# Output projection: block sums of the merged activations moved out of the weight feed into a side generator that stages them in DRAM

A Trainium2 kernel in Tile, reviewed for correctness before it was run.

## The reference

~~~python
import jax, jax.numpy as jnp
from jax import lax
import numpy as np
D_MODEL = 1024
BATCH = 1
SEQ = 2048
DEPTH = 1
HEAD_A = 64
N_HEADS_A = 8
C_A = N_HEADS_A * HEAD_A
R_DECAY = 64
R_ICLR = 64
R_VRES = 32
GN_EPS = HEAD_A * 1e-5
C_B = 512
CONV_W = 3
C_C = 512
POOL_WINDOWS = (2, 4, 8, 16)
N_POOL_GROUPS = 4
G_C = C_C // N_POOL_GROUPS
N_BRANCH = 3
BRANCH_W = 512
NORM_EPS = 1e-6
N_RWKV_IN = 4 * C_A + R_DECAY + R_ICLR
N_CONV_IN = 4 * C_B
N_POOL_IN = 2 * C_C
N_GATE_IN = N_BRANCH * D_MODEL
N_IN = N_RWKV_IN + N_CONV_IN + N_POOL_IN + N_GATE_IN
kernel_name = 'hybrid_rwkv7_shortconv_pool_gated_parallel'
def rms_norm(x, g):
    xf = x.astype(jnp.float32)
    y = xf * lax.rsqrt(jnp.mean(xf * xf, axis=-1, keepdims=True) + NORM_EPS)
    return (y * g.astype(jnp.float32)).astype(x.dtype)
def token_shift(p, mu):
    p_prev = jnp.pad(p, ((0, 0), (1, 0), (0, 0)))[:, :-1]
    return p + (p_prev - p) * mu
def _rwkv7_step(state, inp):
    r_t, w_t, k_t, v_t, a_t, b_t = inp
    sa = jnp.einsum('bhvk,bhk->bhv', state, a_t)
    state = (state * w_t[:, :, None, :] + sa[..., None] * b_t[:, :, None, :]
             + v_t[..., None] * k_t[:, :, None, :])
    y_t = jnp.einsum('bhvk,bhk->bhv', state, r_t)
    return state, y_t
def rwkv7_branch(p_rwkv, w0, w_up, a0, a_up, k_k, k_a, r_k, gn_w, gn_b, v_first, vres):
    bsz, slen, _ = p_rwkv.shape
    dt = p_rwkv.dtype
    f32 = jnp.float32
    r, k, v, z, wd, ad = jnp.split(
        p_rwkv, [C_A, 2 * C_A, 3 * C_A, 4 * C_A, 4 * C_A + R_DECAY], axis=-1)
    w = -jax.nn.softplus(-(w0 + jnp.tanh(wd) @ w_up).astype(f32)) - 0.5
    v_layer = v
    if vres is not None:
        vd, v0, v_up = vres
        v = v + (v_first - v) * jax.nn.sigmoid(v0 + vd @ v_up)
    a = jax.nn.sigmoid(a0 + ad @ a_up)
    heads = lambda t: t.reshape(bsz, slen, N_HEADS_A, HEAD_A).astype(f32)
    kk = heads(k * k_k)
    kk = kk / jnp.maximum(jnp.sqrt(jnp.sum(kk * kk, axis=-1, keepdims=True)), 1e-12)
    k = k * (1 + (a - 1) * k_a)
    rh, kh, vh, ah = heads(r), heads(k), heads(v), heads(a)
    decay = heads(jnp.exp(-jnp.exp(w)))
    seq_major = lambda t: jnp.transpose(t, (1, 0, 2, 3))
    state0 = jnp.zeros((bsz, N_HEADS_A, HEAD_A, HEAD_A), f32)
    _, y = lax.scan(_rwkv7_step, state0,
                    (seq_major(rh), seq_major(decay), seq_major(kh), seq_major(vh),
                     seq_major(-kk), seq_major(kk * ah)))
    y = jnp.transpose(y, (1, 0, 2, 3))
    mean = jnp.mean(y, axis=-1, keepdims=True)
    var = jnp.mean(jnp.square(y - mean), axis=-1, keepdims=True)
    y = ((y - mean) * lax.rsqrt(var + GN_EPS)).reshape(bsz, slen, C_A)
    y = y * gn_w.astype(f32) + gn_b.astype(f32)
    bonus = jnp.sum(rh * kh * r_k.astype(f32), axis=-1, keepdims=True) * vh
    y = y + bonus.reshape(bsz, slen, C_A)
    out = y.astype(dt) * jax.nn.silu(z)
    return out, v_layer
def short_conv_branch(p_conv, conv_w):
    b, c, u, z = jnp.split(p_conv, 4, axis=-1)
    cu = c * u
    y = lax.conv_general_dilated(
        cu, conv_w[:, None, :], window_strides=(1,), padding=[(CONV_W - 1, 0)],
        dimension_numbers=('NWC', 'WIO', 'NWC'), feature_group_count=C_B)
    return b * y * jax.nn.silu(z)
def pool_branch(p_pool, pool_w, pool_scale):
    u, z = jnp.split(p_pool, 2, axis=-1)
    bsz, slen, _ = u.shape
    f32 = jnp.float32
    ug = u.reshape(bsz, slen, N_POOL_GROUPS, G_C).astype(f32)
    csum = jnp.cumsum(ug, axis=1)
    t = jnp.arange(1, slen + 1, dtype=f32)
    outs = []
    for gi, win in enumerate(POOL_WINDOWS):
        cg = csum[:, :, gi]
        prev = jnp.pad(cg, ((0, 0), (win, 0), (0, 0)))[:, :slen]
        cnt = jnp.minimum(t, float(win))[None, :, None]
        outs.append((cg - prev) / cnt - ug[:, :, gi])
    pooled = jnp.stack(outs, axis=2)
    mixed = jnp.einsum('bsgc,gcd->bsgd', pooled, pool_w.astype(f32)).reshape(bsz, slen, C_C)
    return (mixed * pool_scale.astype(f32)).astype(u.dtype) * jax.nn.silu(z)
def setup_inputs(seed: int = 0) -> dict:
    key = jax.random.key(seed)
    ks = iter(jax.random.split(key, 32))
    nrm = lambda shape, scale: scale * jax.random.normal(next(ks), shape, jnp.float32)
    uni = lambda shape, lo, hi: jax.random.uniform(next(ks), shape, jnp.float32, lo, hi)
    L = DEPTH
    Lv = DEPTH - 1
    return {
        'x': nrm((BATCH, SEQ, D_MODEL), 1.0),
        'pre_norm_w': 1.0 + nrm((L, D_MODEL), 0.1),
        'post_norm_w': 1.0 + nrm((L, D_MODEL), 0.1),
        'w_in': nrm((L, D_MODEL, N_IN), D_MODEL ** -0.5),
        'mu_shift': uni((L, N_RWKV_IN), 0.0, 1.0),
        'rwkv_w0': uni((L, C_A), -6.0, -1.0),
        'rwkv_w_up': nrm((L, R_DECAY, C_A), 0.1 * R_DECAY ** -0.5),
        'rwkv_a0': nrm((L, C_A), 0.1),
        'rwkv_a_up': nrm((L, R_ICLR, C_A), R_ICLR ** -0.5),
        'rwkv_k_k': 0.85 + nrm((L, C_A), 0.05),
        'rwkv_k_a': 1.0 + nrm((L, C_A), 0.05),
        'rwkv_r_k': nrm((L, N_HEADS_A, HEAD_A), 0.1),
        'rwkv_gn_w': 1.0 + nrm((L, C_A), 0.1),
        'rwkv_gn_b': nrm((L, C_A), 0.02),
        'vres_down': nrm((Lv, D_MODEL, R_VRES), D_MODEL ** -0.5),
        'vres_mu': uni((Lv, R_VRES), 0.0, 1.0),
        'vres_v0': nrm((Lv, C_A), 0.1),
        'vres_up': nrm((Lv, R_VRES, C_A), R_VRES ** -0.5),
        'conv_w': nrm((L, CONV_W, C_B), CONV_W ** -0.5),
        'pool_w': nrm((L, N_POOL_GROUPS, G_C, G_C), G_C ** -0.5),
        'pool_scale': 1.0 + nrm((L, C_C), 0.1),
        'w_branch': nrm((L, N_BRANCH, BRANCH_W, D_MODEL), BRANCH_W ** -0.5),
        'w_out': nrm((L, D_MODEL, D_MODEL), D_MODEL ** -0.5),
    }
def reference(x, pre_norm_w, post_norm_w, w_in, mu_shift, rwkv_w0, rwkv_w_up, rwkv_a0,
              rwkv_a_up, rwkv_k_k, rwkv_k_a, rwkv_r_k, rwkv_gn_w, rwkv_gn_b, vres_down,
              vres_mu, vres_v0, vres_up, conv_w, pool_w, pool_scale, w_branch, w_out):
    bsz, slen, _ = x.shape
    v_first = None
    for l in range(DEPTH):
        h = rms_norm(x, pre_norm_w[l])
        if l == 0:
            w_cat = w_in[l]
        else:
            w_cat = jnp.concatenate([w_in[l], vres_down[l - 1]], axis=1)
        p = h @ w_cat
        p_rwkv, p_conv, p_pool, p_gate = jnp.split(
            p[..., :N_IN],
            [N_RWKV_IN, N_RWKV_IN + N_CONV_IN, N_RWKV_IN + N_CONV_IN + N_POOL_IN], axis=-1)
        p_rwkv = token_shift(p_rwkv, mu_shift[l])
        if l == 0:
            vres = None
        else:
            vres = (token_shift(p[..., N_IN:], vres_mu[l - 1]), vres_v0[l - 1], vres_up[l - 1])
        y_a, v_layer = rwkv7_branch(p_rwkv, rwkv_w0[l], rwkv_w_up[l], rwkv_a0[l], rwkv_a_up[l],
                                    rwkv_k_k[l], rwkv_k_a[l], rwkv_r_k[l], rwkv_gn_w[l],
                                    rwkv_gn_b[l], v_first, vres)
        if l == 0:
            v_first = v_layer
        y_b = short_conv_branch(p_conv, conv_w[l])
        y_c = pool_branch(p_pool, pool_w[l], pool_scale[l])
        ys = jnp.stack([y_a, y_b, y_c], axis=0)
        proj = jnp.einsum('nbsc,ncd->nbsd', ys, w_branch[l])
        gates = jax.nn.sigmoid(p_gate.reshape(bsz, slen, N_BRANCH, D_MODEL))
        merged = jnp.einsum('bsnd,nbsd->bsd', gates, proj)
        out = merged @ w_out[l]
        x = x + rms_norm(out, post_norm_w[l])
    return x
_drawn_inputs = setup_inputs
def setup_inputs(seed=0):
    import zlib
    import numpy as np
    out = dict(_drawn_inputs(seed))
    spreads = {}
    factors = {'rwkv_w_up': 33.002, 'rwkv_a0': 4.165, 'rwkv_k_k': 8.262, 'rwkv_gn_b': 7.843}
    for name, (base, spread) in spreads.items():
        noise = np.random.default_rng([zlib.crc32(name.encode()), seed]).standard_normal(out[name].shape)
        drawn = base * np.exp(spread * noise) if base else spread * noise
        out[name] = __import__('jax').numpy.asarray(drawn.astype(out[name].dtype))
    for name, factor in factors.items():
        out[name] = (out[name] * factor).astype(out[name].dtype)
    return out
~~~

## The kernel before

This version passed the check below.

Parts that the change does not touch are left out, as marked.

~~~python
import math
from contextlib import ExitStack
import concourse.bass as bass
import concourse.tile as tile
from concourse import mybir
from concourse.masks import make_identity
from concourse._compat import with_exitstack
F32 = mybir.dt.float32
F32R = mybir.dt.float32r
BF16 = mybir.dt.bfloat16
AF = mybir.ActivationFunctionType
ALU = mybir.AluOpType
AX = mybir.AxisListType
PSUM = bass.MemoryType.PSUM
P = 128
D = 1024
T = 2048
TH = 1024
BLK = 512
HK = 4
OPS = ("B11", "T1", "T2", "B21", "B22", "T3", "T4")
NB = TH // BLK
KT = D // P
C_A = 512
NCT = 4
N_RWKV = 4 * C_A + 128
OFF_CONV = N_RWKV
OFF_POOL = OFF_CONV + 4 * 512
OFF_GATE = OFF_POOL + 2 * 512
GN_EPS = 64 * 1e-5
NORM_EPS = 1e-6
WINDOWS = (2, 4, 8, 16)
DECAY = math.exp(-0.5)
V_MU = 0
V_W0 = 17
V_A0 = 21
V_KK = 25
V_KA = 29
V_RK = 33
V_GNW = 37
V_GNB = 41
V_CONV = 45
V_PS = 57
V_N = 61
@with_exitstack
def trunk_kernel(ctx, tc, x, pre_norm_w, post_norm_w, w_in, mu_shift, rwkv_w0, rwkv_w_up,
                 rwkv_a0, rwkv_a_up, rwkv_k_k, rwkv_k_a, rwkv_r_k, rwkv_gn_w, rwkv_gn_b,
                 conv_w, pool_w, pool_scale, w_branch, w_out, out):
    nc = tc.nc
    pe, act, dve, pool, sp = nc.tensor, nc.scalar, nc.vector, nc.gpsimd, nc.sync
    xT = x[0]
    outT = out[0]
    w_in = w_in[0]
    w_branch = w_branch[0]
    w_out = w_out[0]
    pool_w = pool_w[0]
    cst = ctx.enter_context(tc.tile_pool(name="cst", bufs=1))
    hp_ = ctx.enter_context(tc.tile_pool(name="hT", bufs=7))
    wp = ctx.enter_context(tc.tile_pool(name="wp", bufs=3))
    wk = ctx.enter_context(tc.tile_pool(name="wk", bufs=8))
    xp = ctx.enter_context(tc.tile_pool(name="xp", bufs=3))
    rp = ctx.enter_context(tc.tile_pool(name="rp", bufs=1))
    ps = ctx.enter_context(tc.tile_pool(name="ps", bufs=4, space=PSUM))
    rD = tc.dram_tile([P, NCT, T], F32, name="rD")
    kD = tc.dram_tile([P, NCT, T], F32, name="kD")
    vD = tc.dram_tile([P, NCT, T], F32, name="vD")
    zD = tc.dram_tile([P, NCT, T], F32, name="zD")
    loraD = [tc.dram_tile([P, NCT, T], F32, name=f"lora{n}D") for n in range(2)]
    yD = [tc.dram_tile([P, NCT, T], F32, name=f"yD{n}") for n in range(3)]
    pD = tc.dram_tile([P, NCT, T], F32, name="pD")
    gD = [tc.dram_tile([KT, P, T], F32, name=f"gD{n}") for n in range(3)]
    mD = tc.dram_tile([P, KT, T], F32, name="mD")
    hD = {o: tc.dram_tile([P, HK, BLK], F32, name=f"hD{o}") for o in OPS}
    wD = {o: tc.dram_tile([P, HK, BLK], F32, name=f"wD{o}") for o in OPS if o[0] == "T"}
    hR = {(0, 0): hD["B11"], (1, 0): hD["B21"], (1, 1): hD["B22"],
          (0, 1): tc.dram_tile([P, HK, BLK], F32, name="hDB12")}
    def chain_bank():
        return ps.tile([P, BLK], F32, tag="ch", name="ch", bufs=2)
    def mm_bank():
        return ps.tile([P, BLK], F32, tag="mm", name="mm", bufs=2)
    def rk_bank():
        return ps.tile([P, BLK], F32, tag="rk", name="rk")
    def work(name):
        return wk.tile([P, BLK + 16], F32, tag="wk", name=name)
    def bc(ap, axis, n):
        u = ap.unsqueeze(axis)
        shape = list(u.shape)
        shape[axis] = n
        return u.to_broadcast(shape)
    def half_of(h):
        return slice(h * 64, h * 64 + 64)
    last_x, last_lo = [None], [None]
    def load_x(j, n):
        tag = ("XA", "BK", "G", "BKs")[n % 4]
        xt = rp.tile([P, D], F32, tag=tag, name="xt", bufs=2 if tag == "XA" else None)
        last_x[0] = sp.dma_start(xt, xT[j * P:(j + 1) * P, :]).ins
        return xt
    ident = cst.tile([P, P], F32, name="ident")
    make_identity(nc, ident)
    junk = cst.tile([P, BLK], BF16, name="junk")
    mhalf = cst.tile([P, 8], F32, name="mhalf")
    pool.memset(mhalf, -0.5)
    x0 = [load_x(0, 0), load_x(4, 1)]
    prow = rp.tile([KT, P], F32, tag="sb", name="prow")
    sp.dma_start(prow, pre_norm_w[0].rearrange("(n p) -> n p", p=P))
    x0 += [load_x(1, 2), load_x(5, 3)]
    pvec = cst.tile([P, KT], F32, name="pvec")
    vec = cst.tile([P, V_N], F32, name="vec")
    def vcol(c):
        return vec[:, c:c + 1]
    def wsplit(src):
        hi = wp.tile([P, HK, P], F32R, tag="wh", name="wh", bufs=4)
        act.copy(hi, src)
        lo = wp.tile([P, HK, P], F32R, tag="wl", name="wl", bufs=4)
        pool.tensor_tensor(lo, src, hi.bitcast(F32), ALU.subtract)
        return hi, lo
    def raw_piece(src):
        w = wp.tile([P, HK, P], F32, tag="ws", name="ws", bufs=6)
        sp.dma_start(w, src)
        return w
    def w_block(w, q, c):
        return w[q * BLK:(q + 1) * BLK, c:c + P].rearrange("(k p) n -> p k n", p=P)
    LEAD = (5, 3, 2)
    feed, fed, ready = [], [0, 0, 0], []
    def supply(ahead=0):
        for stage, lead in enumerate(LEAD):
            while fed[stage] < min(len(feed), taken[0] + ahead + lead):
                f = feed[fed[stage]][stage]
                fed[stage] += 1
                w = f() if f else None
                if stage == 2:
                    ready.append(w)
    def take():
        supply(1)
        taken[0] += 1
        return ready.pop(0)
    taken = [0]
    def product(bank, wt, op, start, stop=True):
        (hi, lo), (th, tl) = wt, op[:2]
        for k in range(HK):
            pe.matmul(bank, hi[:, k, :], th[k], start=start and k == 0, stop=False, skip_group_check=True)
            pe.matmul(bank, hi[:, k, :], tl[k], start=False, stop=False, skip_group_check=True)
            pe.matmul(bank, lo[:, k, :], th[k], start=False, stop=stop and k == HK - 1, skip_group_check=True)
    sums = [pool]
    tail = [None]
    class Pair:
        def __init__(self, ops, blocks, sink):
            self.ops, self.blocks, self.sink = ops, blocks, sink
            self.w = {}
            w = self.w
            def load(*ns):
                def f():
                    for n in ns:
                        w[n] = raw_piece(self.blocks()[n])
                return f
            def add(o, a, b, op):
                def f():
                    if o == "s":
                        w[o] = wp.tile([P, HK, P], F32, tag="s", name="s", bufs=1)
                    sums[0].tensor_tensor(w[o], w[a], w[b], op)
                return f
            def split(n):
                return lambda: wsplit(w[n])
            self.feed = [(load(0), None, split(0)),
                         (load(2, 3), add(2, 2, 3, ALU.add), split(2)),
                         (None, add("s", 2, 0, ALU.subtract), split("s")),
                         (load(1), None, split(1)),
                         (None, add(2, 1, "s", ALU.subtract), split(2)),
                         (None, add(0, 3, "s", ALU.subtract), split(0))]
            self.last = (None, None, split(3))
            self.early = 2
        def run(self):
            ops, sink = self.ops(), self.sink
            ch = chain_bank()
            product(ch, take(), ops["B11"], True)
            yield
            p1 = work("p1")
            act.copy(p1[:, 16:], ch)
            bb = mm_bank()
            product(bb, take(), ops["T1"], True)
            yield
            p5 = work("p5")
            act.copy(p5[:, 16:], bb)
            yield from flush()
            product(ch, take(), ops["T2"], False)
            yield
            u2 = work("u2")
            act.copy(u2[:, 16:], ch)
            b2 = mm_bank()
            product(b2, take(), ops["B21"], True)
            yield
            dve.tensor_tensor(p1[:, 16:], p1[:, 16:], b2, ALU.add)
            sink(0, 0, p1[:, 16:], p1)
            product(bb, take(), ops["B22"], False)
            yield
            dve.tensor_tensor(u2[:, 16:], u2[:, 16:], bb, ALU.add)
            sink(0, 1, u2[:, 16:], u2)
            product(ch, take(), ops["T3"], False)
            yield
            dve.tensor_tensor(p5[:, 16:], p5[:, 16:], ch, ALU.add)
            sink(1, 1, p5[:, 16:], p5)
            def last():
                product(ch, take(), ops["T4"], False)
                yield
                sink(1, 0, ch, None)
            tail[0] = last
    def flush():
        if tail[0]:
            last, tail[0] = tail[0], None
            yield from last()
    def in_pair(ops, c1, c2, sink):
        return Pair(ops, lambda: [w_block(w_in, q, c) for c in (c1, c2) for q in range(2)], sink)
    class Other:
        last, early = None, 0
        def __init__(self, blocks, body):
            def entry(src):
                got = []
                return (lambda: got.append(raw_piece(src)), None, lambda: wsplit(got[0]))
            self.feed, self.body = [entry(b) for b in blocks], body
        def run(self):
            yield from flush()
            yield from self.body()
    def single(ops, c, sink):
        def body():
            h = ops()
            a1, a2 = take(), take()
            ba, bb = mm_bank(), mm_bank()
# ... lines 228 to 230 left out
            act.copy(p1[:, 16:], ba)
            product(bb, a1, h["T1"], True, False)
            yield
            product(ba, a2, h["B21"], False)
            yield
            first = sink(0, ba)
            product(bb, a2, h["B22"], False)
            yield
            dve.tensor_tensor(p1[:, 16:], p1[:, 16:], bb, ALU.add)
            second = sink(1, p1[:, 16:])
            up = take()
            yield from first(up)
            yield from second(up)
        return Other([w_block(w_in, q, c) for q in range(2)], body)
    turn = [False]
    stores, puts = [[], []], []
    def store(dst, src):
        stores[1].append((dst, src))
    def put_off(f):
        puts.append(f)
    def after_product():
        for dst, src in stores.pop(0):
            sp.dma_start(dst, src)
        stores.append([])
        if puts:
            puts.pop(0)()
    def new_op(o):
        hi = hp_.tile([P, HK, BLK], F32R, tag="hh", name=f"h{o}")
        lo = hp_.tile([P, HK, BLK], F32, tag="hl", name=f"l{o}")
        return [hi[:, k, :] for k in range(HK)], [lo[:, k, :].bitcast(F32R) for k in range(HK)]
    def spare_op(o):
        hi = rp.tile([P, HK, BLK], F32R, tag="G", name=f"h{o}")
        lo = [rp.tile([P, 2, BLK], F32R, tag="XA", name=f"l{o}", bufs=2) for _ in range(2)]
        return [hi[:, k, :] for k in range(HK)], [lo[k // 2][:, k % 2, :] for k in range(HK)]
    def land(op, srcs, raw=None):
        raw = raw or [t.bitcast(F32) for t in op[1]]
        for t, src in zip(raw, srcs):
            sp.dma_start(t, src)
        return (*op, raw)
    def fill(op):
        for hi, lo, raw in zip(*op):
            act.copy(hi, raw)
            dve.tensor_tensor(lo, raw, hi.bitcast(F32), ALU.subtract)
    def plan(steps):
        for n in range(max(steps) + 1):
# ... lines 276 to 278 left out
    def normalise(xs, dg=None):
        ss = xp.tile([P, 4], F32, tag="ss", name="ss")
# ... lines 281 to 286 left out
    def transposed(xt, q, o, dg=None):
        bank = rk_bank()
        for k in range(HK):
            ks = slice(k * P, (k + 1) * P)
            if dg is None:
                pe.transpose(bank[:, ks], xt[:, ks], ident)
            else:
                pe.matmul(bank[:, ks], xt[:, ks], dg, start=True, stop=True)
        dve.tensor_tensor(o.rearrange("p (k t) -> p k t", k=HK), bank.rearrange("p (k t) -> p k t", k=HK),
                          bc(pvec[:, q * HK:(q + 1) * HK], 2, P), ALU.mult)
    LO = [pool if c == "p" else dve for c in "pdpdppddddd"]
    def first_ops(x0):
        ops = {o: (hp_.tile([P, HK, BLK], F32R, tag="hh", name=f"h{o}"),
                   hp_.tile([P, HK, BLK], F32R, tag="hl", name=f"l{o}")) for o in OPS}
        xs = dict(zip((0, 4, 1, 5), x0))
        pps = rk_bank()
        pe.transpose(pps[:, :KT], prow, ident[0:KT, 0:KT])
        dve.tensor_copy(pvec, pps[:, :KT])
        tiles, diag = {}, {}
        def fetch(j):
            for b in range(2):
                jj = j + 4 * b
                xt = xs[jj] if jj in xs else load_x(jj, 2 * j + b)
                tiles[j, b] = [xt[:, q * BLK:(q + 1) * BLK] for q in range(2)]
                dg = diag[j, b] = rp.tile([P, P], F32, tag=("sa", "sc")[b], name="dg")
                normalise(tiles[j, b], dg)
        fetch(0)
        for j in range(4):
            B = {}
# ... lines 316 to 367 left out
    def stage_sums(block, dst):
        for k in range(2 * HK):
            k, cs = k // 2, slice(k % 2 * 256, k % 2 * 256 + 256)
            B = {}
# ... lines 372 to 402 left out
    def rwkv_pair(half, h, c):
        later = []
        def sink(e, b, val, _):
            if (e, b) == (1, 1):
                later.append(val)
# ... lines 408 to 412 left out
    def rwkv_single(half, h, c):
        up = []
        def load_up():
            up.append(wp.tile([P, HK, P], F32, tag="ws", name="up", bufs=6))
            for n, w in enumerate((rwkv_w_up, rwkv_a_up)):
                sp.dma_start(up[0][half_of(n)], w[0].rearrange("k (i n) -> k i n", i=NCT))
        def sink(b, val):
            t0 = half * TH + b * BLK
            sh = rwkv_cols(half, c, b, val)
            th, tl = [wk.tile([P, BLK + 16], F32R, tag="wk", name=t)[:, :BLK] for t in ("th", "tl")]
# ... lines 423 to 443 left out
    def el(name):
        return rp.tile([P, 8, 65], F32, tag="e", name=name, bufs=11)
# ... lines 446 to 458 left out
    def both(f):
        for h in range(2):
            f(h, half_of(h))
    def quarters(bank, src):
        for a in range(2 * NCT):
            both(lambda h, hs: pe.matmul(bank[hs, a * 64:a * 64 + 64], src[hs, a], ident[hs, hs], start=True, stop=True))
    def group_head(g):
# ... lines 466 to 482 left out
        S = el("S")
        dve.tensor_tensor_scan(flat(S), smask, flat(sw), 0.0, ALU.mult, ALU.add)
        rs = rp.tile([P, 8], F32, tag="rs", name="rs", bufs=2)
# ... lines 486 to 488 left out
        EG, EN = el("EG"), el("EN")
# ... lines 490 to 496 left out
        BK = rp.tile([P, 2, 2 * NCT, 64], F32, tag="BK", name="BK")
# ... lines 498 to 500 left out
        XA = rp.tile([P, 2 * NCT, 2, 64], F32, tag="XA", name="XA", bufs=2)
# ... lines 502 to 506 left out
    def group_tail(g, by, v):
        t0 = g * P
        m = rp.tile([P, 3, 8], F32, tag="gst", name="gst")
# ... lines 510 to 546 left out
    def rwkv_group(g, head, before, following):
        r, v, EG, rs, BK, XA = head
        after, got = [None], [None]
        def step(n=1, begin=False):
            if begin and following is not None:
                after[0] = group_head(following)
# ... lines 553 to 560 left out
        G = rp.tile([P, 2, 2, 2 * NCT, 64], F32, tag="G", name="G")
        vt = rp.tile([P, 2 * NCT, 64], F32, tag="vt", name="vt")
# ... lines 563 to 579 left out
        BKs = rp.tile([P, 2, 2 * NCT, 64], F32, tag="BKs", name="BKs")
# ... lines 581 to 592 left out
        NBt = rp.tile([P, 16, 16], F32, tag="BK", name="NB")
# ... lines 594 to 601 left out
        Tt = rp.tile([P, 8, 16], F32, tag="sa", name="Tt")
        tmp = rp.tile([P, 8, 16], F32, tag="sb", name="Ttmp")
# ... lines 604 to 621 left out
        Td = rp.tile([P, 2 * NCT, 64], F32, tag="BK", name="Td")
# ... lines 623 to 632 left out
        X = rp.tile([P, 2 * NCT, 32], F32, tag="sb", name="X")
# ... lines 634 to 642 left out
        T1 = rp.tile([P, 2 * NCT, 32], F32, tag="sc", name="T1")
# ... lines 644 to 650 left out
        M1 = rp.tile([P, 2 * NCT, 32], F32, tag="sb", name="M1")
# ... lines 652 to 667 left out
        for c in range(2):
            SV, SN = state[c], state[1 - c]
# ... lines 670 to 678 left out
            R = rp.tile([P, NCT, 64], F32, tag="sa", name="R")
# ... lines 680 to 683 left out
            U = rp.tile([P, NCT, 64], F32, tag="sc", name="U")
# ... lines 685 to 696 left out
            for i in range(NCT):
# ... lines 698 to 701 left out
                both(lambda h, hs: pe.matmul(by[hs, ys], XA[hs, a, 1], SV[hs, i], start=False, stop=False,
                                             skip_group_check=True))
                both(lambda h, hs: pe.matmul(by[hs, ys], G[hs, 0, 1, a], U[hs, i], start=False, stop=True,
                                             skip_group_check=True))
            yield from step()
        for _ in before:
            yield
        if after[0] is not None:
            got[0] = yield from after[0]
            yield
        return got[0], group_tail(g, by, v)
    def silu2(val):
        t = work("silu")[:, :BLK]
        act.activation(t, val, AF.Tanh, scale=0.5)
        dve.scalar_tensor_tensor(t, t, 1.0, val, ALU.add, ALU.mult)
        return t
    def conv_tile(half, h, i):
        def col(n):
            return OFF_CONV + n * 512 + i * P
        got, ys = {}, {}
        def conv(e, b, val, _):
            got[e, b] = val
            for b in range(NB):
                if b in ys or (0, b) not in got or (1, b) not in got or (b == 1 and 0 not in ys):
                    continue
                c, u = got[0, b], got[1, b]
                cu = work("cu")
                dve.tensor_copy(cu[:, 0:2], cvc[:, i, :])
                dve.tensor_tensor(cu[:, 2:BLK + 2], c, u, ALU.mult)
                dve.tensor_copy(cvc[:, i, :], cu[:, BLK:BLK + 2])
                act.activation(c, cu[:, 2:BLK + 2], AF.Copy, scale=qcv[:, 8 + i:9 + i])
                dve.scalar_tensor_tensor(c, cu[:, 1:BLK + 1], qcv[:, 4 + i:5 + i], c, ALU.mult, ALU.add)
                dve.scalar_tensor_tensor(c, cu[:, 0:BLK], qcv[:, i:i + 1], c, ALU.mult, ALU.add)
                ys[b] = c
        done = []
        def gated(e, b, val, _):
            dve.tensor_tensor(ys[b], ys[b], silu2(val) if e else val, ALU.mult)
            done.append(b)
            if done.count(b) == 2:
                t0 = half * TH + b * BLK
                store(yD[1][:, i, t0:t0 + BLK], ys[b])
        return [in_pair(h, col(1), col(2), conv), in_pair(h, col(0), col(3), gated)]
    def pool_tile(half, h, i):
        w = WINDOWS[i]
        def sink(e, b, val, u):
            t0 = half * TH + b * BLK
            if e:
                store(yD[2][:, i, t0:t0 + BLK], silu2(val))
                return
            dve.tensor_copy(u[:, 0:16], plc[:, i, :])
# ... lines 752 to 754 left out
            while step < w:
                o = bufs[n % 2]
                x0 = 2 * step - 1
                dve.tensor_tensor(o[:, x0:], cur[:, x0:], cur[:, x0 - step:BLK + 16 - step], ALU.add)
                cur = o
                step *= 2
# ... lines 761 to 763 left out
            if half == 0 and b == 0:
                cnt = xp.tile([P, 16], F32, tag="cnt", name="cnt", bufs=1)
# ... lines 766 to 768 left out
                dve.tensor_tensor(pl[:, 0:16], cur[:, 16:32], cnt, ALU.mult)
                dve.tensor_tensor(pl[:, 0:16], pl[:, 0:16], u[:, 16:32], ALU.subtract)
                o = 16
            dve.scalar_tensor_tensor(pl[:, o:BLK], cur[:, 16 + o:], 1.0 / w, u[:, 16 + o:], ALU.mult, ALU.subtract)
            store(pD[:, i, t0:t0 + BLK], pl[:, :BLK])
        return in_pair(h, OFF_POOL + i * P, OFF_POOL + 512 + i * P, sink)
    def mix_pooled(half):
        for i in range(NCT):
            pw = work("pw")[:, :P]
            sp.dma_start(pw, pool_w[i])
            for b in range(NB):
                t0 = half * TH + b * BLK
                pl, z = work("pl")[:, :BLK], work("z")[:, :BLK]
                sp.dma_start(pl, pD[:, i, t0:t0 + BLK])
                sp.dma_start(z, yD[2][:, i, t0:t0 + BLK])
                yield
                if b == 0:
                    pwh = wp.tile([P, P], F32R, tag="pwh", name="pwh", bufs=1)
                    act.copy(pwh, pw)
                    pwl = wp.tile([P, P], F32R, tag="pwl", name="pwl", bufs=1)
                    pool.tensor_tensor(pwl, pw, pwh.bitcast(F32), ALU.subtract)
                ph = wk.tile([P, BLK + 16], F32R, tag="wk", name="ph")[:, :BLK]
                act.copy(ph, pl)
                pr = pl.bitcast(F32R)
                dve.tensor_tensor(pr, pl, ph.bitcast(F32), ALU.subtract)
                yield
                bk = rk_bank()
                pe.matmul(bk, pwh, ph, start=True, stop=False)
                pe.matmul(bk, pwh, pr, start=False, stop=False)
                pe.matmul(bk, pwl, ph, start=False, stop=True)
                dve.scalar_tensor_tensor(z, bk, qps[:, i:i + 1], z, ALU.mult, ALU.mult)
                store(yD[2][:, i, t0:t0 + BLK], z)
                yield
    def gate_pair(half, h, n, d):
        def sink(e, b, val, tile_):
            t = work("gate")[:, :BLK] if tile_ is None else val
            act.activation(t, val, AF.Tanh, scale=0.5)
            t0 = half * TH + b * BLK
            store(gD[n][d + e, :, t0:t0 + BLK], t)
        return in_pair(h, OFF_GATE + n * D + d * P, OFF_GATE + n * D + (d + 1) * P, sink)
    def y_blocks(half, n, b):
        t0 = half * TH + b * BLK
        return [yD[n][:, i, t0:t0 + BLK] for i in range(NCT)]
    def more(name):
        return flat(el(name))
    gate_order = [(half, d, n) for half in range(2) for d in range(KT) for n in (1, 2, 0)]
    gate_next = []
    def gates():
        while gate_order and len(gate_next) < 2:
            half, d, n = gate_order.pop(0)
            gs = []
            for b in range(NB):
                t0 = half * TH + b * BLK
                gt = work("g")
                sp.dma_start(gt[:, :BLK], gD[n][d, :, t0:t0 + BLK])
                gs.append(gt[:, :BLK])
            gate_next.append(gs)
        return gate_next.pop(0)
    def merge_tile(half, ys, d):
        def body():
            acc = [None] * NB
            for n in (1, 2, 0):
                gs = gates()
                w = take()
                turn[0] = not turn[0]
                for b in range(NB):
                    bank = mm_bank() if turn[0] else chain_bank()
                    product(bank, w, ys[n, b], True)
                    yield
                    dve.scalar_tensor_tensor(gs[b], gs[b], 1.0, bank, ALU.add, ALU.mult)
                    if acc[b] is None:
                        acc[b] = gs[b]
                    else:
                        pool.tensor_tensor(acc[b], acc[b], gs[b], ALU.add)
            for b in range(NB):
                t0 = half * TH + b * BLK
                store(mD[:, d, t0:t0 + BLK], acc[b])
        return Other([w_block(w_branch[n], 0, d * P) for n in (1, 2, 0)], body)
    def wo_block(q, b, k, cs):
        r0 = q * BLK + k * P
        return w_out[r0:r0 + P, b * BLK + cs.start:b * BLK + cs.stop]
    def wo_blocks(o):
        if o[0] == "T":
            return [wD[o][:, k, :] for k in range(HK)]
        return [wo_block(int(o[1]) - 1, int(o[2]) - 1, k, slice(0, BLK)) for k in range(HK)]
    def out_pair(ops, post, j):
        xs, vals, ss = {}, {}, {}
        def begin():
            for e in range(2):
                ss[e] = xp.tile([P, 4], F32, tag="ss", name="so")
                for b in range(2):
                    xs[e, b] = more("xr")
                    sp.dma_start(xs[e, b], xT[(j + e) * P:(j + e + 1) * P, b * BLK:(b + 1) * BLK])
        def sink(e, b, val, _):
            vals[e, b] = val
            act.activation(junk, val, AF.Square, accum_out=ss[e][:, b:b + 1])
            if (e, 1 - b) not in vals:
                return
            rstd(ss[e])
            for b in range(2):
                es = slice(b * BLK, (b + 1) * BLK)
                val = vals[e, b]
                o = val if (e, b) != (1, 0) else work("o")[:, :BLK]
                def last(b=b, val=val, o=o, es=es):
                    dve.scalar_tensor_tensor(o, val, ss[e][:, 3:4], post[0][:, es], ALU.mult, ALU.mult)
                    dve.tensor_tensor(xs[e, b], xs[e, b], o, ALU.add)
                    store(outT[(j + e) * P:(j + e + 1) * P, es], xs[e, b])
                if (e, b) == (1, 0):
                    last()
                else:
                    put_off(last)
        def m_block(q, e):
            return mD[:, q * HK:(q + 1) * HK, (j + e) * P:(j + e + 1) * P]
        job = Pair(ops, lambda: [m_block(q, e) for e in range(2) for q in range(2)], sink)
        job.begin = begin
        return job
    class Side:
        def __init__(self, gen, rate):
            self.gen, self.rate = gen, rate
            self.credit = self.pause = 0.0
            self.done = False
        def advance(self):
            self.credit += self.rate
            while self.credit >= self.pause and not self.done:
                self.credit -= self.pause
                try:
                    n = next(self.gen)
                    self.pause = 1 if n is None else n
                except StopIteration:
                    self.done = True
        def finish(self):
            for _ in self.gen:
                pass
            self.done = True
    ops = first_ops(x0)
    vrow = rp.tile([P, P], F32, tag="sa", name="vrow")
    pool.memset(vrow, 0.0)
    for col, n, src in ((V_MU, 17, mu_shift[0]), (V_W0, 4, rwkv_w0[0]),
                        (V_A0, 4, rwkv_a0[0]), (V_KK, 4, rwkv_k_k[0]), (V_KA, 4, rwkv_k_a[0]),
                        (V_RK, 4, rwkv_r_k[0].rearrange("h d -> (h d)")), (V_GNW, 4, rwkv_gn_w[0]),
                        (V_GNB, 4, rwkv_gn_b[0]), (V_CONV, 12, conv_w[0].rearrange("j c -> (j c)")),
                        (V_PS, 4, pool_scale[0])):
        sp.dma_start(vrow[col:col + n, :], src.rearrange("(n p) -> n p", p=P))
    vps = rk_bank()
    pe.transpose(vps[:, :P], vrow, ident)
    dve.tensor_copy(vec, vps[:, :V_N])
    dvec = cst.tile([P, 61], F32, name="dvec")
    used = [0]
    def derived(c, n, s1, s2):
        t = dvec[:, used[0]:used[0] + n]
        used[0] += n
        dve.tensor_scalar(t, vec[:, c:c + n], s1, s2, ALU.mult, ALU.add)
        return t
    omu = derived(V_MU, 17, -1.0, 1.0)
# ... lines 923 to 931 left out
    blockones = cst.tile([P, P], F32, name="blockones")
# ... lines 933 to 935 left out
    gmask = cst.tile([P, P], BF16, name="gmask")
# ... lines 937 to 942 left out
    smask = cst.tile([P, BLK], BF16, name="smask")
    pool.memset(smask, 1.0)
    pool.memset(smask.rearrange("p (c t) -> p c t", t=64)[:, :, 0:1], 0.0)
    tinit = cst.tile([P, 8, 16], BF16, name="tinit")
# ... lines 947 to 951 left out
    shc = cst.tile([P, 17], F32, name="shc")
    pool.memset(shc, 0.0)
    cvc = cst.tile([P, NCT, 2], F32, name="cvc")
    pool.memset(cvc, 0.0)
    plc = cst.tile([P, NCT, 16], F32, name="plc")
    pool.memset(plc, 0.0)
    state = [cst.tile([P, NCT, 64], F32, name=f"state{c}") for c in range(2)]
    pool.memset(state[0], 0.0)
    qones = cst.tile([P, NCT, P], F32, name="qones")
    for i in range(NCT):
        dve.tensor_scalar(qones[:, i], blockones, qrk[:, i:i + 1], None, ALU.mult)
    one = cst.tile([P, 1], F32, name="one")
    pool.memset(one, 1.0)
    TT = cst.tile([P, 2 * NCT, 64], F32, name="TT")
    pool.memset(TT, 0.0)
    td = tc.dram_tile([4, 2 * NCT, 32, 32], F32, name="td")
    sp.dma_start(td.rearrange("q a s t -> (q a s t)").rearrange("(p f) -> p f", p=P), TT[:, 0:4].rearrange("p a t -> p (a t)"))
    H = [ops, {}]
    Y = [{}, {}]
    WO = {}
    post = []
    def op_of(half):
        return lambda: H[half]
    def proj(half):
        jobs = [rwkv_pair(half, op_of(half), c) for c in (4, 6, 0, 2, 8, 10, 12, 14)]
        return jobs[:2] + [rwkv_single(half, op_of(half), 16)] + jobs[2:]
    def brew(place, key, srcs, where, first, then, staged=False):
        def begin():
            place[key] = land(where(), srcs(), [more("wo") for _ in range(HK)] if staged else None)
        return {first: [begin], then: [lambda: fill(place[key])]}
    def steps(*parts):
        all_ = {}
# ... lines 984 to 987 left out
    def h_plan():
        at = zip(OPS, ((0, 4), (1, 5), (3, 7), (4, 8), (5, 9), (6, 10), (9, 13)))
        return plan(steps(*[brew(H[1], o, lambda o=o: [hD[o][:, k, :] for k in range(HK)], lambda o=o: new_op(o), *t)
                            for o, t in at]))
    def y_plan(half, at):
        keys = [(n, b) for n in (1, 2, 0) for b in range(NB)]
        return plan(steps(*[brew(Y[half], o, lambda o=o: y_blocks(half, *o), lambda o=o: new_op(f"y{o[0]}"), *t)
                            for o, t in zip(keys, at)]))
    def wo_plan():
        at = ((0, 4), (1, 5), (6, 10), (7, 11), (8, 12), (9, 13), (10, 15))
        def begin():
            post.append(rp.tile([P, D], F32, tag="BKs", name="post"))
            sp.dma_start(post[0], post_norm_w[0].partition_broadcast(P))
        return plan(steps({0: [begin]}, *[brew(WO, o, lambda o=o: wo_blocks(o),
                                               lambda o=o: spare_op(o) if o == "T1" else new_op(o), *t,
                                               staged=o[0] == "B")
                                          for o, t in zip(OPS, at)]))
    program = []
    def job(j, *sides):
        program.append((j, sides))
    groups = [Side(rwkv_groups(range(half * 8, half * 8 + 8)), 1) for half in range(2)]
    mixes = [Side(mix_pooled(0), 24 / 46), Side(mix_pooled(1), 24 / 80)]
    stages = [Side(stage_ops(1), 80 / 86), Side(stage_sums(wo_block, wD), 24 / 60)]
    first = proj(0)
    for j in first:
        job(j, *([groups[0]] if j is first[-1] else []))
    for half in range(2):
        side = groups[half]
        for i in range(NCT):
            for j in conv_tile(half, op_of(half), i):
                job(j, side, *([stages[0]] if half == 0 and i == 3 else []))
        for i in range(NCT):
            job(pool_tile(half, op_of(half), i), side, *([stages[0]] if half == 0 else []))
        extra = [stages[half]] + ([mixes[1]] if half else [])
        load = Side(h_plan() if half == 0 else y_plan(0, ((0, 4), (1, 5), (3, 8), (4, 9), (5, 10), (6, 12))), 1)
        for n in (1, 2, 0):
            for d in range(0, KT, 2):
                j = gate_pair(half, op_of(half), n, d)
                if n == 0 and d == KT - 2:
                    program.append(stages[half].finish)
                    if half:
                        program.append(mixes[1].finish)
                    job(j, side, load)
                else:
                    job(j, side, *extra)
        if half == 0:
            second = proj(1)
            for n, j in enumerate(second):
                if n == len(second) - 1:
                    program.append(side.finish)
                job(j, side if n < len(second) - 1 else groups[1], *([mixes[0]] if n > 1 else []), load)
            program.append(mixes[0].finish)
    late = Side(y_plan(1, ((2, 5), (6, 10), (7, 11), (8, 12), (9, 13), (10, 15))), 1)
    for d in range(KT):
        if d == KT - 1:
            program.append(groups[1].finish)
        job(merge_tile(0, Y[0], d), groups[1], load, *([late] if d >= KT - 2 else []))
    late_w = Side(wo_plan(), 1)
    for d in range(KT):
        job(merge_tile(1, Y[1], d), late, *([late_w] if d >= KT - 2 else []))
    for j in range(0, T // P, 2):
        job(out_pair(lambda: WO, post, j), late_w)
    queued = None
    for entry in program:
        if isinstance(entry, tuple):
            j = entry[0]
            part = list(j.feed)
            if queued:
                part.insert(j.early, queued)
            feed.extend(part)
            queued = j.last
    feed.append(queued)
    def execute(first):
        for n, entry in enumerate(program):
            if (n == 0) != first:
                continue
            if not isinstance(entry, tuple):
                entry()
                continue
            j, sides = entry
            if hasattr(j, "begin"):
                j.begin()
            for _ in j.run():
                supply(1)
                after_product()
                for side in sides:
# ... lines 1074 to 1079 left out
    with tc.manual_schedule(engines={mybir.EngineType.PE, mybir.EngineType.DVE, mybir.EngineType.Activation,
                                     mybir.EngineType.Pool, mybir.EngineType.SP}):
        with tc.issue_after(last_x[0]), tc.issue_after(last_lo[0]):
            execute(True)
        execute(False)
_INS = ["x", "pre_norm_w", "post_norm_w", "w_in", "mu_shift", "rwkv_w0", "rwkv_w_up", "rwkv_a0", "rwkv_a_up",
        "rwkv_k_k", "rwkv_k_a", "rwkv_r_k", "rwkv_gn_w", "rwkv_gn_b", "conv_w", "pool_w", "pool_scale",
        "w_branch", "w_out"]
def kernel(**inputs):
    import numpy as _np
    import concourse.bacc as _bacc
    from concourse.bass_utils import run_bass_kernel_spmd as _run
    nc = _bacc.Bacc("TRN2", target_bir_lowering=False, num_devices=1, dynamic_dma_scratch_size=1024)
    arrays, args = {}, []
    for name in _INS:
        a = _np.ascontiguousarray(inputs[name])
        arrays[f"in_{name}"] = a
        args.append(nc.dram_tensor(f"in_{name}", a.shape, mybir.dt.from_np(a.dtype), kind="ExternalInput").ap())
    args.append(nc.dram_tensor("out", (1, T, D), F32, kind="ExternalOutput").ap())
# ... lines 1099 to 1103 left out
~~~

## The change

The seven-product block scheme of the output projection needs four sums of `mD` blocks per pair of row tiles, and these were formed on Pool inside the feed of every `out_pair`. The change forms them ahead of time on the vector engine in a generator `out_sums`, which writes them to four DRAM tiles `oD`. The first half of the sequence is summed during the second half's merge jobs, the second half during the first output pairs. `Pair` gains a `made` mode whose feed is seven plain load-and-split entries, so Pool keeps only the low-part subtraction.

~~~diff
--- before.py
+++ after.py
@@ -71,8 +71,9 @@
     gD = [tc.dram_tile([KT, P, T], F32, name=f"gD{n}") for n in range(3)]
     mD = tc.dram_tile([P, KT, T], F32, name="mD")
     hD = {o: tc.dram_tile([P, HK, BLK], F32, name=f"hD{o}") for o in OPS}
     wD = {o: tc.dram_tile([P, HK, BLK], F32, name=f"wD{o}") for o in OPS if o[0] == "T"}
+    oD = [tc.dram_tile([P, HK, T // 2], F32, name=f"oD{n}") for n in range(4)]
     hR = {(0, 0): hD["B11"], (1, 0): hD["B21"], (1, 1): hD["B22"],
           (0, 1): tc.dram_tile([P, HK, BLK], F32, name="hDB12")}
     def chain_bank():
         return ps.tile([P, BLK], F32, tag="ch", name="ch", bufs=2)
@@ -143,9 +144,9 @@
             pe.matmul(bank, lo[:, k, :], th[k], start=False, stop=stop and k == HK - 1, skip_group_check=True)
     sums = [pool]
     tail = [None]
     class Pair:
-        def __init__(self, ops, blocks, sink):
+        def __init__(self, ops, blocks, sink, made=False):
             self.ops, self.blocks, self.sink = ops, blocks, sink
             self.w = {}
             w = self.w
             def load(*ns):
@@ -160,16 +161,20 @@
                     sums[0].tensor_tensor(w[o], w[a], w[b], op)
                 return f
             def split(n):
                 return lambda: wsplit(w[n])
+            self.early = 2
+            if made:
+                self.feed = [(load(n), None, split(n)) for n in range(6)]
+                self.last = (load(6), None, split(6))
+                return
             self.feed = [(load(0), None, split(0)),
                          (load(2, 3), add(2, 2, 3, ALU.add), split(2)),
                          (None, add("s", 2, 0, ALU.subtract), split("s")),
                          (load(1), None, split(1)),
                          (None, add(2, 1, "s", ALU.subtract), split(2)),
                          (None, add(0, 3, "s", ALU.subtract), split(0))]
             self.last = (None, None, split(3))
-            self.early = 2
         def run(self):
             ops, sink = self.ops(), self.sink
             ch = chain_bank()
             product(ch, take(), ops["B11"], True)
@@ -850,8 +855,27 @@
     def wo_blocks(o):
         if o[0] == "T":
             return [wD[o][:, k, :] for k in range(HK)]
         return [wo_block(int(o[1]) - 1, int(o[2]) - 1, k, slice(0, BLK)) for k in range(HK)]
+    def out_sums(half):
+        for b in range(NB):
+            for k in range(HK):
+                t0 = half * TH + b * BLK
+                got = [more("ma") for _ in range(2)]
+                for q in range(2):
+                    sp.dma_start(got[q], mD[:, q * HK + k, t0:t0 + BLK])
+                yield
+                yield
+                a, c = [t.rearrange("p (j e t) -> p e j t", e=2, t=P) for t in got]
+                made = more("ms").rearrange("p (n j t) -> p n j t", n=2, t=P)
+                s1, s = made[:, 0], made[:, 1]
+                dve.tensor_tensor(s1, a[:, 1], c[:, 1], ALU.add)
+                dve.tensor_tensor(s, s1, a[:, 0], ALU.subtract)
+                dve.tensor_tensor(c[:, 0], c[:, 0], s, ALU.subtract)
+                dve.tensor_tensor(c[:, 1], c[:, 1], s, ALU.subtract)
+                for d, src in zip(oD, (s1, s, c[:, 0], c[:, 1])):
+                    store(d[:, k, t0 // 2:t0 // 2 + 256].rearrange("p (j t) -> p j t", t=P), src)
+                yield
     def out_pair(ops, post, j):
         xs, vals, ss = {}, {}, {}
         def begin():
             for e in range(2):
@@ -878,9 +902,12 @@
                 else:
                     put_off(last)
         def m_block(q, e):
             return mD[:, q * HK:(q + 1) * HK, (j + e) * P:(j + e + 1) * P]
-        job = Pair(ops, lambda: [m_block(q, e) for e in range(2) for q in range(2)], sink)
+        def blocks():
+            s = [d[:, :, j * 64:j * 64 + P] for d in oD]
+            return [m_block(0, 0), s[0], s[1], m_block(1, 0), s[2], s[3], m_block(1, 1)]
+        job = Pair(ops, blocks, sink, made=True)
         job.begin = begin
         return job
     class Side:
         def __init__(self, gen, rate):
@@ -1042,12 +1069,13 @@
         if d == KT - 1:
             program.append(groups[1].finish)
         job(merge_tile(0, Y[0], d), groups[1], load, *([late] if d >= KT - 2 else []))
     late_w = Side(wo_plan(), 1)
+    presum, resum = [Side(out_sums(half), 1) for half in range(2)]
     for d in range(KT):
-        job(merge_tile(1, Y[1], d), late, *([late_w] if d >= KT - 2 else []))
+        job(merge_tile(1, Y[1], d), late, *([late_w] if d >= KT - 2 else []), *([presum] if 1 <= d < KT - 2 else []))
     for j in range(0, T // P, 2):
-        job(out_pair(lambda: WO, post, j), late_w)
+        job(out_pair(lambda: WO, post, j), late_w, resum)
     queued = None
     for entry in program:
         if isinstance(entry, tuple):
             j = entry[0]
~~~

## The check

The check is the build for the chip, then a run in the instruction-level simulator with its race detector on. The run must end, and the outputs must be finite and agree with the reference within bounds. The ways it can end:

A. it passes
B. a data race: two accesses to the same memory (SBUF, PSUM or DRAM) that nothing orders, a PSUM bank conflict among them
C. a semaphore race: a wait that different increments can meet, or an increment or clear that is not ordered with a wait and can change what the wait sees
D. deadlock or hang: instructions wait on each other for ever, whether the build finds the cycle, the simulator stops, or the run times out
E. NaN or inf turns up in an output or on the way
F. wrong values: finite, but they differ from the reference by more than the check allows
G. a read of memory that was never written or still holds another tile's data, or an access out of bounds
H. the build refuses the kernel: no space, an operand or instruction that the hardware rules do not allow, or a check of the builder such as low-precision accumulation
I. the chip stops the program with an error

## The review, before the run

**Algebra and layout.** The old feed used A11, S1 = A21+A22, S2 = S1−A11, A12, A12−S2, A22−S2, A22. The new `blocks()` returns `[m_block(0, 0), s[0], s[1], m_block(1, 0), s[2], s[3], m_block(1, 1)]`, and `out_sums` writes exactly those values in that order. Column `t0 // 2 + j*128 + t` agrees with the read `d[:, :, j * 64:j * 64 + P]`. `c[:, 1]` is read for `s1` before it is overwritten. This is safe.

**DRAM order, first half.** `presum` starts at d=1 of the second merge. The last `mD` store of the first half goes out at the second `after_product` of d=0. It needs 25 `next` calls and has 30 advances, the first of which makes two calls. It ends with d=4, and its last stores go out in d=5. The first `oD` load is issued no earlier than d=6. Safe.

**DRAM order, second half.** `resum` first reads blocks 0 and 4, stored long before. Block 7 is stored at product 2 of the output phase and read at advance 9. Sums for b=0 are stored by product 13; pair j=8 loads them around product 23. Sums for b=1 are stored by 25 and loaded from about 37. Safe.

**Weight slots.** "ws" has 6 buffers. Loads run 5 ahead and splits 2 ahead, so about 4 raw pieces wait at once. "wh" and "wl" use is unchanged. Safe.

**Tag "e", 11 slots.** This deserves the least trust. `more()` takes a slot of `bufs=11`. It now serves both the four `xr` tiles of each output pair and three tiles per step of `out_sums`.

Number products and `after_product` calls from 1 in the output phase. Job 0 has six products.

- Job 0's four `xr` tiles are loaded before product 1. The sink of (0,1) puts off both row-0 finishes after product 5. The first runs in `after_product` 6, and its store is issued two calls later, at 8. The others are stored at 9, 11 and 12. All four are live when job 1 begins, after call 6.
- `resum` makes two `next` calls on its first advance because `self.credit = self.pause = 0.0`. It therefore loads step m=1 at advance 3, computes it at advance 5 and loads m=2 at advance 6.
- The stores of m=1 are appended after call 5, so they are issued at call 7. After advance 6, four tiles are held: `c` and `made` of m=1, and both `ma` tiles of m=2.

`j.begin()` of job 1 then loads four more `xr` tiles: 4 + 4 + 4 = 12 against 11 slots. The twelfth is `xs[1, 1]`.

What could free a slot?

- Job 0's `xr` tiles need SP stores at call 8 and later.
- `c` and `made` of m=1 need the SP stores at call 7.
- The new `xr` tiles and `got[1]` of m=2 also end in later SP stores.
- `got[0]` of m=2 is last read by the DVE sums, but those write a new `made` tile. That tile stands behind `xs[1, 1]` for a slot of the same tag.

SP is listed in `tc.manual_schedule`, so it issues in written order. The Trainium skill's "DMA: Bandwidth & Descriptors" states that a DMA's wait is taken on the issuing sequencer before dispatch. The load of `xs[1, 1]` thus holds SP in front of the very stores it waits for. Job 1's further weight loads stand behind it as well.

The result does not rest on the doubled first call. Without it, loading m=2 at advance 7 gives 8 `xr` + 4 = 12 before call 8. With it, advance 21 reaches 12 again. The old kernel peaked at 8. Three tiles per step would fit exactly, but the delayed store makes two steps overlap, for four.

**Earlier phases.** `presum` holds at most 4 "e" tiles. The "wo" staging begins at d=6, after `presum` has drained, and finishes at d=7.

**Hidden lines.** The execute loop's omitted tail is assumed to advance each side once per product, as the rates imply.

Chances: A 8%, B 1%, C 1%, D 83%, E 0.5%, F 2%, G 1.5%, H 2.5%, I 0.5%.

Forecast: D

## The result

The version deadlocked.

~~~text
DeadlockException: Deadlock detected!
Tile xr_22181 (needed by I-22182, InstDMACopy from kernel.py::885) is waiting for a slot of tag 'e' of pool 'rp' (bufs=11); all of that tag's slots are held by ma_22089, ma_22167, ma_22168, ms_22137, xr_21992, xr_21994, xr_21997, xr_21999, xr_22174, xr_22176, xr_22179.
If the tiles on a line above must be live at the same time, raise bufs= for their tag or give some of them another tag.
  line 1127, in kernel: with tile.TileContext(nc) as tc:
~~~

## The repair

A later version passed the same check. Against the failing version:

~~~diff
--- before.py
+++ after.py
@@ -850,37 +850,39 @@
                 store(mD[:, d, t0:t0 + BLK], acc[b])
         return Other([w_block(w_branch[n], 0, d * P) for n in (1, 2, 0)], body)
     def wo_block(q, b, k, cs):
         r0 = q * BLK + k * P
         return w_out[r0:r0 + P, b * BLK + cs.start:b * BLK + cs.stop]
     def wo_blocks(o):
         if o[0] == "T":
             return [wD[o][:, k, :] for k in range(HK)]
         return [wo_block(int(o[1]) - 1, int(o[2]) - 1, k, slice(0, BLK)) for k in range(HK)]
-    def out_sums(half):
-        for b in range(NB):
-            for k in range(HK):
-                t0 = half * TH + b * BLK
-                got = [more("ma") for _ in range(2)]
+    def out_sums(half, at, places):
+        def unit(n):
+            b, k = divmod(n, HK)
+            t0 = half * TH + b * BLK
+            got = []
+            def begin():
+                got.extend(places(n))
                 for q in range(2):
                     sp.dma_start(got[q], mD[:, q * HK + k, t0:t0 + BLK])
-                yield
-                yield
-                a, c = [t.rearrange("p (j e t) -> p e j t", e=2, t=P) for t in got]
-                made = more("ms").rearrange("p (n j t) -> p n j t", n=2, t=P)
+            def then():
+                a, c = [t.rearrange("p (j e t) -> p e j t", e=2, t=P) for t in got[:2]]
+                made = got[2].rearrange("p (n j t) -> p n j t", n=2, t=P)
                 s1, s = made[:, 0], made[:, 1]
                 dve.tensor_tensor(s1, a[:, 1], c[:, 1], ALU.add)
                 dve.tensor_tensor(s, s1, a[:, 0], ALU.subtract)
                 dve.tensor_tensor(c[:, 0], c[:, 0], s, ALU.subtract)
                 dve.tensor_tensor(c[:, 1], c[:, 1], s, ALU.subtract)
                 for d, src in zip(oD, (s1, s, c[:, 0], c[:, 1])):
                     store(d[:, k, t0 // 2:t0 // 2 + 256].rearrange("p (j t) -> p j t", t=P), src)
-                yield
+            return {at[n]: [begin], at[n] + 2: [then]}
+        return plan(steps(*[unit(n) for n in range(2 * HK)]))
     def out_pair(ops, post, j):
         xs, vals, ss = {}, {}, {}
         def begin():
             for e in range(2):
                 ss[e] = xp.tile([P, 4], F32, tag="ss", name="so")
                 for b in range(2):
                     xs[e, b] = more("xr")
                     sp.dma_start(xs[e, b], xT[(j + e) * P:(j + e + 1) * P, b * BLK:(b + 1) * BLK])
         def sink(e, b, val, _):
@@ -1064,19 +1066,25 @@
                     program.append(side.finish)
                 job(j, side if n < len(second) - 1 else groups[1], *([mixes[0]] if n > 1 else []), load)
             program.append(mixes[0].finish)
     late = Side(y_plan(1, ((2, 5), (6, 10), (7, 11), (8, 12), (9, 13), (10, 15))), 1)
     for d in range(KT):
         if d == KT - 1:
             program.append(groups[1].finish)
         job(merge_tile(0, Y[0], d), groups[1], load, *([late] if d >= KT - 2 else []))
     late_w = Side(wo_plan(), 1)
-    presum, resum = [Side(out_sums(half), 1) for half in range(2)]
+    free = []
+    def places(n):
+        if not free:
+            free.extend(new_op("m"))
+        return [t.bitcast(F32) for t in free[n % 2][:3]]
+    presum = Side(out_sums(0, range(0, 24, 3), lambda n: [more("ma") for _ in range(3)]), 1)
+    resum = Side(out_sums(1, (0, 1, 5, 6, 10, 11, 15, 16), places), 1)
     for d in range(KT):
         job(merge_tile(1, Y[1], d), late, *([late_w] if d >= KT - 2 else []), *([presum] if 1 <= d < KT - 2 else []))
     for j in range(0, T // P, 2):
         job(out_pair(lambda: WO, post, j), late_w, resum)
     queued = None
     for entry in program:
         if isinstance(entry, tuple):
             j = entry[0]
             part = list(j.feed)
~~~

## Why

**Who holds, who waits, in code order.** The tag is "e" of pool "rp", with `bufs=11`. `more()` returns tiles of this tag, and the failing version calls it from two places in the output phase: `xs[e, b] = more("xr")` in `out_pair`, and `more("ma")` and `more("ms")` in `out_sums`. The holders come first:

- Four old `xr` tiles (21992 to 21999), from the previous pair's `begin()`.
- `ma_22089` and `ms_22137`, left from one step of `out_sums`. They are `c` and `made`, whose contents were passed to `store(...)` and not yet sent.
- `ma_22167` and `ma_22168`, the two loads of the following step.
- `xr_22174`, `xr_22176` and `xr_22179`, the first three tiles of the new pair.

That is 4 + 2 + 2 + 3 = 11. The waiter, `xr_22181`, is the fourth load of the new pair.

**Why no slot comes back.** `store` only appends to `stores[1]`, and `after_product` sends it two calls later.

- With six products in the first output job and one advance per product, the first of which makes two `next` calls, the second step's sums are formed at advance 5. Their stores go out at call 7.
- The old pair's first `xr` store goes out at call 8.
- The next `j.begin()` runs after call 6, so both releases lie behind the waiting load in SP's written order, and SP is under `manual_schedule`.
- The two newer `ma` tiles wait for sums that write another `made` tile. That tile stands behind `xr_22181` in the order of the same tag.

The load waits for stores queued after it on its own engine. This closes the cycle.

**What the repair does.** It takes the second generator off the tag. `resum` is built with `places`, which takes one `new_op("m")` from pool `hp_` and uses three strips of its "hh" tile and three of its "hl" tile in turn: `free[n % 2][:3]`. `T1` of the output weights uses `spare_op`, so the six others plus "m" come to the seven buffers of each tag. In the output phase "e" then carries only `xr`, at most eight while two pairs overlap.

This is a cure: `resum`'s claim on the tag is gone, and no check is switched off.

The times `(0, 1, 5, 6, 10, 11, 15, 16)` belong to the new storage. A strip set is loaded again five steps later. Sums formed at step 2 have stores sent around call 4, before the reload at step 5, provided `plan` runs one step per advance.

**What has nothing to do with it.** `presum` keeps tag "e" and the same spacing of three steps. Its recasting into `begin` and `then` serves the shared form, and it had already drained. The algebra, `oD`, and the `made` mode of `Pair` are untouched.

**Not settled.** The message does not name the pair or the step. The holders match the first boundary between output jobs, but the end of `execute` and the body of `plan` are left out. No run isolates the parts of the repair. Raising `bufs` by one would admit this waiter; whether space and later trips allow it is not run.

## On a chip

The build stops, so no program reaches a chip. Had this order been emitted, SP would wait for ever on a load that precedes its own releasing stores: the code gives that order, and the Trainium skill's "Debugging Trainium Hangs" lists an unsatisfiable set of waits as a usual cause of a hang. No hardware run is shown.

## The review in hindsight

The forecast was right, and the deciding step was to count one tag across two interleaved users: "4 + 4 + 4 = 12 against 11 slots. The twelfth is `xs[1, 1]`." The tool's list has the same make-up: four old `xr`, three new ones, one `ma` and one `ms` from a finished step, and two `ma` from the next.

Two details carried the count. The review followed the two-call delay of `store`, which keeps `c` and `made` alive while the next step is already loading. It also placed each release in SP's order relative to the new load, which shows a stall that cannot resolve.

It further closed the route through `got[0]`, by noting that the sums need a `made` tile queued behind the waiter. It repeated the count without the doubled first `next` call, so the result did not depend on that detail. It stated its assumption about the omitted tail of `execute`, and the run does not contradict it. No real flaw shows.

## What to carry to other kernels

When a change adds a second user to a shared tile tag, add up the live tiles of all users at the moment their lifetimes overlap, not per user. Count a tile as live until its last access, here its store, has completed, which cannot be before that store is issued; a deferred store list can make two steps of a generator overlap. Then check, in the issuing engine's order, whether the load that finds no free slot stands before the store that frees one. If it does, that order is fixed (here by `manual_schedule`), and no other holder can be released without that load, a temporary shortage of slots becomes a deadlock.
